# A change to a kernel

A Trainium2 kernel in raw Bass. Each change is traced through the code before it is run; then its result is given, and at the end why.

## The inputs

From the reference program:

~~~python
D_MODEL = 1024
BATCH = 1
SEQ = 512
DEPTH = 1
MEM_LEN = 256
HEAD_DIM = 64
N_DIFF_HEADS = 4
DIFF_V_DIM = 2 * HEAD_DIM
N_FOX_HEADS = 8
N_MEM_HEADS = 4
MEM_HEAD_DIM = D_MODEL // N_MEM_HEADS
D_FF = 4 * D_MODEL
N_BUCKETS = 32
MAX_DISTANCE = 128
Q_BLOCK = 128
EPS = 1e-6
DIFF_QK_W = N_DIFF_HEADS * 2 * HEAD_DIM
DIFF_V_W = N_DIFF_HEADS * DIFF_V_DIM
FOX_W = N_FOX_HEADS * HEAD_DIM
IN_SPLITS = [DIFF_QK_W, DIFF_QK_W, DIFF_V_W, FOX_W, FOX_W, FOX_W, N_FOX_HEADS, D_MODEL, D_MODEL]
IN_COLS = int(sum(IN_SPLITS))
IN_OFFSETS = [int(v) for v in np.cumsum(IN_SPLITS)[:-1]]
DEPTH_2 = 2
N_EVEN = (DEPTH_2 + 1) // 2
N_ODD = DEPTH_2 // 2
XA_HEADS = 4
XA_HEAD_DIM = D_MODEL // XA_HEADS
POOL_W = D_MODEL // 2
POOL_WINDOWS = (2, 4, 8, 16)
N_POOL_GROUPS = len(POOL_WINDOWS)
POOL_GROUP = POOL_W // N_POOL_GROUPS
CONV_W = D_MODEL // 2
CONV_K = 31
MLA_HEADS = 16
QK_NOPE = 64
QK_ROPE = 32
V_HEAD = 64
Q_LORA = 384
KV_LORA = 256
ROPE_THETA = 10000.0
D_FF_2 = 2816
def setup_inputs(seed=0):
    out = dict(first_inputs(seed))
    for name, value in second_inputs(seed + 1).items():
        if name != "x":
            out[name + "_2"] = value
    return out
def setup_inputs(seed=0):
    import zlib
    import numpy as np
    out = dict(_drawn_inputs(seed))
    spreads = {}
    factors = {'lambda_k1': 3.832,
     'lambda_q2': 4.063,
     'g_subln': 5.878,
     'g_mix': 3.012,
     'g_mem_q': 8.0,
     'g_mem_kv': 8.0,
     'g_mlp': 3.087,
     'norm_mix_g_2': 6.795,
     'norm_xa_g_2': 8.0,
     'norm_mem_g_2': 8.0,
     'norm_ffn_g_2': 5.169,
     'ffn_conv_b_2': 8.0,
     'pool_scale_2': 8.0,
     'conv_dw_b_2': 8.0,
     'conv_ln_g_2': 8.0,
     'conv_ln_b_2': 34.835,
     'mla_q_norm_g_2': 8.0,
     'mla_kv_norm_g_2': 8.0,
     'final_norm_g_2': 8.422}
    for name, (base, spread) in spreads.items():
        noise = np.random.default_rng([zlib.crc32(name.encode()), seed]).standard_normal(out[name].shape)
        drawn = base * np.exp(spread * noise) if base else spread * noise
        out[name] = __import__('jax').numpy.asarray(drawn.astype(out[name].dtype))
    for name, factor in factors.items():
        out[name] = (out[name] * factor).astype(out[name].dtype)
    return out
~~~

## The kernel

This version passes the check below. Parts that the changes do not touch are left out, as marked.

~~~python
from contextlib import ExitStack
import numpy as np
import concourse.bass as bass
from concourse import mybir
ALU = mybir.AluOpType
ACT = mybir.ActivationFunctionType
F32 = mybir.dt.float32
FR = mybir.dt.float32r
BF16 = mybir.dt.bfloat16
I32 = mybir.dt.int32
AX_X = mybir.AxisListType.X
P = 128
T = 512
TT = T // P
D = 1024
KD = D // P
MEM = 256
MT = MEM // P
# ... lines 19 to 23 left out
XA_HEADS = 4
# ... lines 25 to 32 left out
def constants():
    keep = np.zeros((P, P + 66), np.float32)
# ... lines 35 to 48 left out
class Ring:
    def __init__(self):
        self.who = []
        self.base = {}
    def add(self, name, who):
        self.base[name] = len(self.who)
        self.who += list(who)
    def done(self, g):
# ... lines 57 to 65 left out
def attention_events(name, heads, lag, extra):
    ev = []
    n = heads * TT
    pending = []
    for step in range(n + lag):
# ... lines 71 to 75 left out
        if pending and pending[0][0] <= step:
            h = pending.pop(0)[1]
            ev.append(("V", h, 0))
            if "M" in extra:
                ev.append(("M", h, 0))
        if step >= lag:
            h, i = divmod(step - lag, TT)
            ev.append(("T", h, i))
            if i == TT - 1:
                pending.append((step + 1, h))
    for _, h in pending:
        ev.append(("V", h, 0))
        if "M" in extra:
            ev.append(("M", h, 0))
    return ev
class Plan:
    def __init__(self):
        self.L = Ring()
        self.S = Ring()
        self.blocks = []
        self.block_end = []
        self.block_base = {}
        self.events = {}
    def weights(self, name, src, nk, cols, places, groups_each):
        self.block_base[name] = len(self.blocks)
# ... lines 101 to 103 left out
def make_plan():
    p = Plan()
    L, S = p.L, p.S
# ... lines 107 to 110 left out
    def feat(name, src, who, cols, row=0, nk=8, width=256, chunk=P):
        per = width // chunk
        L.add(name, who * (per * len(cols)))
        p.weights(name, src, nk, width, [(row, c) for c in cols], per)
# ... lines 115 to 144 left out
        p.events[name] = (ev, at)
    attention("diff", DIFF_HEADS, 3, "v", 2, extra="M")
    def gates(tag, col, out):
        for half in (0, 1):
# ... lines 149 to 171 left out
    def mlp(name, nf, up, up_who, down, second=None):
        L.base[name] = len(L.who)
        p.block_base[name] = len(p.blocks)
# ... lines 175 to 202 left out
    mlp("ffn0", FF2 // 256, [("ffn_w_up_2:0", FF2, "a"), ("ffn_w_up_2:0", 0, "v")], None, "ffn_w_down_2:0")
    a_norm()
    feat("dq", "mla_w_dq_dkv_2", "v", [0, 256])
    L.add("dq2", "vv")
    p.weights("dq2", "mla_w_dq_dkv_2", 8, 160, [(0, 512)], 2)
# ... lines 208 to 214 stand in the diff
        attention(f"mla{half}", 8, 3, "a", 1)
    feat("mla_o", "mla_w_o_2", "v", [0, 256, 512, 768])
    cross(2, "xa_wq_2:1", "xa_wkv_2:1", "xa_wo_2:1")
    a_norm()
    mlp("ffn1", FF2 // 256, [("ffn_w_up_2:1", FF2, "a"), ("ffn_w_up_2:1", 0, "v")], None, "ffn_w_down_2:1")
# ... lines 220 to 224 left out
ROUND = 12582912.0
TWO_PI = (6.28125, 2029 * 2.0 ** -20, 2 * np.pi - 6.28125 - 2029 * 2.0 ** -20)
PI32 = 3.1415925
TAPS = 4 * CONV_K
U = {"diff": 0, "fox": 16, "xa0": 48, "xa1": 64, "mla0": 80, "mla1": 112, "xa2": 144}
# ... lines 230 to 248 left out
def build(nc, A, out):
    plan = make_plan()
    L, S = plan.L, plan.S
    COL, NCOL = vector_columns()
# ... lines 253 to 265 left out
    def weight(name):
        name, _, layer = name.partition(":")
        a = A[name]
        return a[int(layer or 0)] if len(a.shape) == 3 else a
    with ExitStack() as ctx:
# ... lines 271 to 279 left out
        keep = sb("keep", [P, P + 66])
# ... lines 281 to 297 left out
        arena = sb("arena", [P, 22016])
        def ar(off, *shape):
            n = int(np.prod(shape))
            assert off + n <= 22016
            v = arena[:, off:off + n]
            if len(shape) == 2:
# ... lines 304 to 314 stand in the diff
        bias8, nck = ar(R0 + 12288, 4, T), ar(R0 + 14336, 2, T)
        merged, sg = ar(R0, 8, T), ar(R0 + 4096, 4, T)
        x_st = ar(R0, TT, D)
        once = ar(R0 + 4096, 768)
        v_st = ar(R0 + 4864, 4, P)
        rel = arena[0:32, R0 + 5376:R0 + 5380]
        lams = ar(R0 + 5400, 4, 64)
        rrow = arena[0:4, R0 + 5700:R0 + 6340]
        bias_up = ar(4096, 4, T)
        fz, fm, fe, flg, fone, fmin = (arena[0:8, o:o + T] for o in (0, 512, 1024, 1536, 2048, 2560))
        cum = sb("cum", [8, T])[:, :]
# ... lines 326 to 334 stand in the diff
        GW, UW = T + CONV_K - 1, T + 16
        gl, up_ = ar(R0, 4, GW), ar(R0 + 2168, 4, UW)
        cvt, sgb = ar(R0 + 4280, 4, T), ar(R0 + 6328, 2, T)
        pw_a, pw_b = ar(R0 + 7352, UW), ar(R0 + 7880, UW)
        pooled = ar(R0 + 8408, 4, T)
        pool_wt = ar(R0 + 10456, 4, P)
        ptmp = ar(R0 + 10968, 16)
# ... lines 342 to 351 stand in the diff
        ps_l = [ctx.enter_context(nc.psum_tensor(f"ps_l{i}", [P, T], F32)) for i in range(4)]
        ps_s = [ctx.enter_context(nc.psum_tensor(f"ps_s{i}", [P, T], F32)) for i in range(4)]
        ld_keep, ld_once, ld_vec, ld_x, ld_small = (sem(s) for s in ("ld_keep", "ld_once", "ld_vec", "ld_x", "ld_small"))
        ld_bias, ld_mem, ld_pw, ld_pos, st_out = (sem(s) for s in ("ld_bias", "ld_mem", "ld_pw", "ld_pos", "st_out"))
        w_loaded = [sem("w_loaded0"), sem("w_loaded1")]
        w_hi_made, w_lo_made = sem("w_hi_made"), sem("w_lo_made")
        l_full, s_full = sem("l_full"), sem("s_full")
        l_free = {"v": sem("l_free_v"), "a": sem("l_free_a")}
# ... lines 360 to 365 left out
        forget_m, forget_l, cum_ready = sem("forget_m"), sem("forget_l"), sem("cum_ready")
# ... lines 367 to 372 left out
        ang_r, sincos, c_sq, c_acc, c_rs, c_h, c_hi, c_lo = (
            sem(s) for s in ("ang_r", "sincos", "c_sq", "c_acc", "c_rs", "c_h", "c_hi", "c_lo"))
        rope_k, rope_q, kpe_put = sem("rope_k"), sem("rope_q"), sem("kpe_put")
        n_vec_dmas = sum((COL[v] + n // P - 1) // P - COL[v] // P + 1 for v, n in VECTORS)
        def wait_group(e, ring, g, i=None, dg=0):
            e.wait_ge(l_full if ring is L else s_full, lin(lambda r: g + 1 + r * dg, i))
        def wait_read(e, ring, g, i=None, dg=0):
            free = l_free if ring is L else s_free
            who = ring.who[g if i is None else g + dg * (i if isinstance(i, int) else 1)]
            e.wait_ge(free[who], lin(lambda r: ring.done(g + r * dg)[1], i))
# ... lines 383 to 385 left out
        def bank(ring, g):
            return (ps_l if ring is L else ps_s)[g % 4]
# ... lines 388 to 399 left out
        def _(sp):
# ... lines 401 to 412 left out
            for name, size in VECTORS:
                v = flat(name).rearrange("(r p) -> r p", p=P)
                r, n = COL[name], size // P
                done = 0
# ... lines 417 to 421 left out
            def load_block(b):
                src, nk, c, r0, c0 = plan.blocks[b]
                if b >= 2:
                    sp.wait_ge(w_hi_made, b - 1)
                    sp.wait_ge(w_lo_made, b - 1)
                w = weight(src)[r0:r0 + nk * P, c0:c0 + c].rearrange("(k p) c -> p k c", p=P)
                sp.dma_start(wview(w_raw, b % 2, nk, c), w).then_inc(w_loaded[b % 2], 16)
            def load_mem(c):
                m = A["mem"] if c == 0 else A["mem_2"]
                sp.dma_start(mem_st, m[0].rearrange("(t p) d -> p t d", p=P)).then_inc(ld_mem, 16)
            load_block(0)
            load_block(1)
            sp.wait_ge(setup_v, 3)
            wait_read(sp, S, S.base["table"])
            sp.dma_start(scratch, rrow).then_inc(ld_bias, 16)
            sp.wait_ge(ld_bias, 16)
# ... lines 438 to 440 left out
            BB = plan.block_base
            def load_range(b0, b1):
                for b in range(max(2, b0), b1):
                    load_block(b)
            load_range(0, BB["proj_b0"])
            wait_group(sp, L, plan.events["fox"][1]["V", FOX_HEADS - 1, 0])
            load_mem(0)
# ... lines 448 to 461 stand in the diff
            for j in range(8):
                wait_read(sp, L, L.base["out"] + j)
                sp.dma_start(out[0].rearrange("(t p) d -> p t d", p=P)[:, :, j * P:(j + 1) * P],
                             o_st[:, :, j * P:(j + 1) * P]).then_inc(st_out, 16)
            sp.wait_ge(st_out, 16 * 8)
        @block.gpsimd
        def _(pool):
# ... lines 469 to 477 left out
        def _(pe):
# ... lines 479 to 508 left out
            def tok(b, g, nk, c, xs, tiles):
                wait_block(b)
                h, l = wview(w_hi, b % 2, nk, c), wview(w_lo, b % 2, nk, c)
                for t in range(tiles):
                    claim(pe, L, g + t)
                    for k in range(nk):
                        xh, xl = xs(k)
                        q = slice(t * P, (t + 1) * P)
                        ins = mm3(bank(L, g + t)[:, 0:c], h[:, k, :], l[:, k, :], xh[:, q], xl[:, q],
                                  k == 0, k == nk - 1, swap=True)
                    ins.then_inc(l_full, 1)
            def xa(k):
# ... lines 521 to 559 left out
            stage("qk_a", xa, ready=h_ready(0))
            g = S.base["flip"]
            pe.wait_ge(ld_bias, 16 * 5)
            for h in range(DIFF_HEADS):
                claim(pe, S, g + h)
# ... lines 565 to 573 stand in the diff
            for k in range(KD):
# ... lines 575 to 580 stand in the diff
            for t in range(TT):
                ins = pe.transpose(bank(S, g)[:, 8 * t:8 * t + 8], cum[:, t * P:(t + 1) * P], ident[0:8, 0:8])
            ins.then_inc(s_full, 1)
            def attention(name, score, values, before=None, turned=None, subln=None, keys=None):
                ev, at = plan.events[name]
# ... lines 586 to 597 left out
            def causal_turn(ubase, buf):
                def turned(g, h, i):
                    claim(pe, L, g)
                    u = TT * h + i
                    pe.wait_ge(u_p, ubase + u + 1)
                    for k in range(i + 1):
                        ins = turn(bank(L, g)[:, k * P:(k + 1) * P], buf(h, i)[:, k * P:(k + 1) * P])
                    ins.then_inc(l_full, 1)
                return turned
            def causal_values(name, rows, vt):
                at = plan.events[name][1]
                def values(g, h):
# ... lines 610 to 617 stand in the diff
            def diff_score(g, h, i):
                if h == 0 and i == 0:
                    wait_read(pe, L, L.base["v_ab"] + 15)
                n = P * (i + 1)
                for s in (0, 1):
                    claim(pe, S, g + s)
                    r = slice(64 * s, 64 * s + 64)
                    pe.matmul(bank(S, g + s)[:, 0:n], qa[r, h, i * P:(i + 1) * P], ka[r, h, 0:n],
                              start=True, stop=True).then_inc(s_full, 1)
            def diff_subln(g, h):
                claim(pe, S, g)
                pe.wait_ge(sub_sq, h + 1)
# ... lines 630 to 636 stand in the diff
                    if half == 0:
                        wait_first()
# ... lines 639 to 655 left out
            attention("fox", fox_score,
                      causal_values("fox", lambda h: slice(64 * (h % 2), 64 * (h % 2) + 64),
                                    lambda h, k: vb[:, k, h * 64:(h + 1) * 64]),
                      turned=causal_turn(U["fox"], lambda h, i: s_buf[:, i, :]), keys=fox_keys)
            gates("b", lambda: wait_read(pe, L, plan.events["fox"][1]["V", FOX_HEADS - 1, 0]))
            stage("w_o", xa, ready=lambda k: pe.wait_ge(m_lo, k + 1))
# ... lines 662 to 674 left out
            def cross(c, k_norm):
# ... lines 676 to 690 left out
                def turned(g, h, i):
                    claim(pe, L, g)
                    u = TT * h + i
                    pe.wait_ge(u_p, U[f"xa{c}"] + u + 1)
# ... lines 695 to 697 left out
                def values(g, h):
                    wait_read(pe, L, at["T", h, TT - 1])
                    for d in (0, 1):
# ... lines 701 to 707 stand in the diff
                    wait_read(pe, L, at["V", k // 2, 0] + k % 2)
                stage(f"xo{c}", xa, ready=o_ready)
            def mlp(name, nf, n_up, k_norm, lo_base):
                b0, g0 = plan.block_base[name], L.base[name]
# ... lines 712 to 776 left out
            for half in (0, 1):
                for j in (0, 1):
                    feat(plan.block_base[f"uq{half}{j}"], L.base[f"uq{half}{j}"], 3, 384, xa,
                         (lambda k: pe.wait_ge(c_lo, k + 1)), chunks=[(96 * q, 96) for q in range(4)])
                b, g = plan.block_base[f"uk{half}"], L.base[f"uk{half}"]
                wait_block(b)
                pe.wait_ge(c_lo, 5)
# ... lines 784 to 799 left out
                        ins = mm3(o, vh_, vl_, xh[:, q], xl[:, q], k == 0, k == 1, swap=True)
                    ins.then_inc(l_full, 1)
# ... lines 802 to 809 stand in the diff
                attention(f"mla{half}", score,
                          causal_values(f"mla{half}", lambda h: slice(64 * (h % 2), 64 * (h % 2) + 64),
                                        lambda h, k: vh[:, k, h * 64:(h + 1) * 64]),
                          turned=causal_turn(U[f"mla{half}"], lambda h, i: s_buf[:, i, :]))
            def mo_ready(k):
                half, h = (0, 2 * k + 1) if k < 4 else (1, 2 * (k - 4) + 1)
                wait_read(pe, L, plan.events[f"mla{half}"][1]["V", h, 0])
# ... lines 817 to 828 left out
        def _(act):
# ... lines 830 to 837 left out
            def step(ins):
                steps[0] += 1
                ins.then_inc(a_step, 1)
            def sync():
                act.wait_ge(a_step, steps[0])
# ... lines 843 to 883 left out
            def norm_rstd(k):
# ... lines 885 to 887 left out
                act.activation(rst, bank(S, g)[:, :], ACT.Ln, bias=eps_col).then_inc(s_free["a"], 1)
                wait_read(act, S, g)
                act.activation(rst, rst, ACT.Exp, scale=-0.5).then_inc(n_rstd, 1)
            def norm_hi(k, between=()):
                for n in range(KD):
                    act.wait_ge(n_h, 8 * k + n + 1)
                    act.activation(A_hi[:, n, :], h32[:, n % 2, :], ACT.Copy).then_inc(n_hi, 1)
# ... lines 895 to 899 left out
            norm_hi(0)
            act.wait_ge(setup_v, 9)
# ... lines 902 to 916 stand in the diff
                    u = plan.events[name][1]
                    if h >= 2:
                        act.wait_ge(l_full, u["V", h - 2, 0] + (2 if name[0] == "x" else 1))
# ... lines 920 to 928 stand in the diff
                g = at[kind, h, i]
                if kind == "S":
                    n = P * (i + 1)
# ... lines 932 to 938 stand in the diff
                    tc(g, h, i)
                if kind == "V":
# ... lines 941 to 944 left out
                if kind == "M":
                    wait_group(act, S, g)
                    act.activation(nck[:, h % 2, :], bank(S, g)[:, :], ACT.Ln, bias=eps_col).then_inc(s_free["a"], 1)
                    wait_read(act, S, g)
                    act.activation(nck[:, h % 2, :], nck[:, h % 2, :], ACT.Exp, scale=-0.5).then_inc(sub_rs, 1)
                    wait_read(act, L, at["V", h, 0])
                    act.activation(B_hi[:, h, :], bias8[:, h, :], ACT.Copy).then_inc(o_hi, 1)
            def mem_rstd(c):
                act.wait_ge(ld_mem, 16 * (c + 1))
                for t in range(MT):
                    act.activation(mem_junk, mem_st[:, t, :], ACT.Square, accum_out=mem_s[:, t:t + 1])\
                        .then_inc(mem_ss, 1)
                    act.wait_ge(mem_ss, (MT + 1) * c + t + 1)
                act.activation(mem_s[:, 2:4], mem_s[:, 0:2], ACT.Ln, bias=eps_col, scale=1.0 / D).then_inc(mem_ss, 1)
                act.wait_ge(mem_ss, (MT + 1) * (c + 1))
                act.activation(mem_s[:, 4:6], mem_s[:, 2:4], ACT.Exp, scale=-0.5).then_inc(mem_rs, 1)
# ... lines 961 to 974 left out
            for kind, h, i in ev:
# ... lines 976 to 984 left out
                if kind == "V":
# ... lines 986 to 989 left out
                    act.activation(B_hi[r, h // 2, :], bank(L, g)[r, :], ACT.Copy).then_inc(o_hi, 1)
# ... lines 991 to 994 left out
            for n in range(KD):
                act.wait_ge(m_ready, n + 1)
                act.activation(A_hi[:, n, :], merged[:, n, :], ACT.Copy).then_inc(m_hi, 1)
# ... lines 998 to 1008 left out
            def cross(c, k_norm, after):
                if c != 1:
                    mem_keys(c)
                norm_rstd(k_norm)
                norm_hi(k_norm, [mem_values(c, v) for v in range(2 if c == 1 else 0, 4)])
# ... lines 1014 to 1022 stand in the diff
                    if kind == "S":
                        u = TT * h + i
                        act.wait_ge(u_nm, NM[f"xa{c}"] + u + 1)
# ... lines 1026 to 1031 left out
                    if kind == "V":
                        for d in (0, 1):
                            wait_group(act, L, g + d)
                            act.activation(A_hi[:, 2 * h + d, :], bank(L, g + d)[:, :], ACT.Copy).then_inc(o_hi, 1)
                hi_and_squares(f"xo{c}", 4, after)
            def mlp_up(f, b, g, ub, hb, i=None):
                for c in (0, 1):
                    wait_group(act, L, g + c, i, 20)
                    act.activation(r32[:, c, :], bank(L, g + c)[:, :], ACT.Relu).then_inc(l_free["a"], 1)
                hi(b + 2, i, 4)
                for c in (0, 1):
                    act.wait_ge(up_f, lin(lambda r: ub + 2 * f + c + 1 + 4 * r, i))
                    act.activation(B_hi[:, 2 * (f % 2) + c, :], f32[:, c, :], ACT.Copy).then_inc(up_hi, 1)
# ... lines 1045 to 1047 left out
            def mlp(k_norm, after):
# ... lines 1049 to 1139 left out
            for q in range(4):
                act.wait_ge(ln_y, q + 1)
                act.activation(ly[:, q, :], cvt[:, q, :], ACT.Silu,
                               bias=cols[:, COL["conv_ln_b_2"] + q:COL["conv_ln_b_2"] + q + 1]).then_inc(ln_s, 1)
            for q in range(4):
                act.wait_ge(ln_s, q + 1)
                act.activation(A_hi[:, q, :], ly[:, q, :], ACT.Copy).then_inc(yb_hi, 1)
# ... lines 1147 to 1152 left out
            act.wait_ge(ang_r, 1)
            act.activation(sinT[64:96, :], sinT[64:96, :], ACT.Sin).then_inc(sincos, 1)
            act.wait_ge(ang_r, 2)
            act.activation(cosT[64:96, :], cosT[64:96, :], ACT.Sin).then_inc(sincos, 1)
            just_hi("dq", 2)
            hi(plan.block_base["dq2"] + 2)
            for n in range(5):
                wait_read(act, L, L.base["dq"] + n)
# ... lines 1161 to 1164 left out
            for j in (0, 1):
                wait_group(act, S, g + j)
                act.activation(crst[:, j, :], bank(S, g + j)[:, :], ACT.Ln, bias=eps_col).then_inc(s_free["a"], 1)
                wait_read(act, S, g + j)
                act.activation(crst[:, j, :], crst[:, j, :], ACT.Exp, scale=-0.5).then_inc(c_rs, 1)
# ... lines 1170 to 1185 stand in the diff
                    act.activation(kh[0:64, q, :], bank(L, g + q)[0:64, :], ACT.Copy).then_inc(l_free["a"], 1)
                for t in range(TT):
                    wait_group(act, L, g + 8 + t)
                    act.activation(vh[:, t, :], bank(L, g + 8 + t)[:, :], ACT.Copy).then_inc(l_free["a"], 1)
                hi(plan.block_base[f"uk{half}"] + 2)
# ... lines 1191 to 1193 left out
                for kind, h, i in ev:
# ... lines 1195 to 1205 left out
                    if kind == "V":
                        r = slice(64 * (h % 2), 64 * (h % 2) + 64)
                        wait_group(act, L, g)
                        dst = A_hi if half else B_hi
                        act.activation(dst[r, h // 2, :], bank(L, g)[r, :], ACT.Copy).then_inc(o_hi, 1)
# ... lines 1211 to 1222 left out
        def _(dve):
            steps = [0]
            def step(ins):
                steps[0] += 1
                ins.then_inc(v_step, 1)
                return steps[0]
            def sync():
                dve.wait_ge(v_step, steps[0])
# ... lines 1231 to 1316 left out
            dve.tensor_scalar(fmin, fz, 0.0, None, ALU.min).then_inc(forget_m, 1)
            dve.tensor_scalar(fone, fz, -1.0, None, ALU.mult).then_inc(forget_m, 1)
            dve.wait_ge(forget_m, 2)
            dve.tensor_tensor(fm, fz, fone, ALU.min).then_inc(forget_m, 1)
            dve.wait_ge(forget_m, 3)
            step(dve.memset(fone, 1.0))
            dve.wait_ge(forget_l, 2)
            step(dve.tensor_tensor(fmin, fmin, flg, ALU.subtract))
            sync()
            dve.tensor_tensor_scan(cum, fone, fmin, 0.0, ALU.mult, ALU.add).then_inc(cum_ready, 1)
            g = S.base["cum"]
            wait_group(dve, S, g)
            dve.tensor_scalar(ck8, bank(S, g)[:, 0:TT * 8], 8.0, None, ALU.mult).then_inc(s_free["v"], 1)
            dve.tensor_scalar(cum, cum, -8.0, None, ALU.mult).then_inc(cum_ready, 1)
            ev, at = plan.events["diff"]
            def combine(h, i):
                n = P * (i + 1)
                u = 2 * (TT * h + i)
                dve.wait_ge(u_exp, u + 2)
                a, b = u % 8, u % 8 + 1
# ... lines 1337 to 1343 stand in the diff
                                         op1=ALU.add).then_inc(u_p, 1)
            for kind, h, i in ev:
                g = at[kind, h, i]
                n = P * (i + 1)
                if kind == "S":
                    for s in (0, 1):
                        u = 2 * (TT * h + i) + s
# ... lines 1351 to 1357 stand in the diff
                        u = 2 * (TT * h + i) + s
                        wait_read(dve, S, g + s)
                        dve.tensor_scalar(nm[:, u % 8:u % 8 + 1], mx[:, u % 8:u % 8 + 1], -0.125, None, ALU.mult)\
# ... lines 1361 to 1365 left out
                if kind == "M":
# ... lines 1367 to 1369 left out
                    dve.scalar_tensor_tensor(out=bias8[:, h, :], in0=bank(L, gv)[:, :], scalar=g08,
                                             in1=nck[:, h % 2, :], op0=ALU.mult, op1=ALU.mult)\
                        .then_inc(l_free["v"], 1)
# ... lines 1373 to 1376 left out
            def gates(tag, half):
                g = L.base[f"proj_{tag}{half}"]
                for j in range(4):
# ... lines 1380 to 1382 left out
                    dst = merged[:, n, :] if tag == "a" else s_buf[:, j, :]
# ... lines 1384 to 1430 left out
            def half_values(name, hi_t, lo_t):
                def values(g, h):
# ... lines 1433 to 1435 left out
                    dve.tensor_tensor(lo_t[r, h // 2, :], bank(L, g)[r, :], hi_t[r, h // 2, :].bitcast(F32),
                                      ALU.subtract).then_inc(l_free["v"], 1)
                return values
            walk("fox", FOX_HEADS, fox_scores, lambda h, i: dve.wait_ge(u_exp, 32 + TT * h + i + 1),
# ... lines 1440 to 1447 left out
            gates("b", 1)
            for n in range(KD):
# ... lines 1450 to 1461 stand in the diff
                    wait_group(dve, L, g + n // 2)
                    dve.wait_ge(mem_hi, 8 * c + 2 * (n // 2) + 2)
                    o = slice(MEM * (n % 2), MEM * (n % 2) + MEM)
                    ins = dve.scalar_tensor_tensor(
# ... lines 1466 to 1468 left out
                    if n % 2:
                        ins.then_inc(l_free["v"], 1)
                        if c == 1:
                            taps(4)
            def cross(c, k_norm, after):
# ... lines 1474 to 1485 left out
                def values(g, h):
                    for d in (0, 1):
                        wait_group(dve, L, g + d)
                        dve.wait_ge(o_hi, OH[name] + 2 * h + d + 1)
# ... lines 1490 to 1496 stand in the diff
                b = L.base["mlp"]
                nf, ub = FF1 // 256, UPB["mlp"]
                def up(f, g, i=None):
                    for c in (0, 1):
# ... lines 1501 to 1503 left out
                        dve.tensor_tensor(f32[:, c, :], r32[:, c, :], r32[:, c, :], ALU.mult).then_inc(up_f, 1)
# ... lines 1505 to 1546 left out
            def taps(count):
                for k in range(tap_n[0], min(tap_n[0] + count, TAPS)):
# ... lines 1549 to 1553 left out
                    else:
                        dve.wait_ge(tap, k - 1)
                        ins = dve.scalar_tensor_tensor(out=cvt[:, q, :], in0=gl[:, q, j:j + T], scalar=w,
# ... lines 1557 to 1559 left out
            for q, w in enumerate(WINDOWS):
                wait_read(dve, L, L.base["pool_u"] + q)
                src, st, d = up_[:, q, :], 0, 1
                for n in range(q + 1):
                    st += d
                    dst = (pw_a, pw_b)[n % 2]
                    step(dve.tensor_tensor(dst[:, st:UW], src[:, st:UW], src[:, st - d:UW - d], ALU.add))
                    sync()
                    src, d = dst, 2 * d
# ... lines 1569 to 1611 left out
            def ffn(name, layer, k_norm, after):
# ... lines 1613 to 1619 left out
                def up(f, g, i=None):
# ... lines 1621 to 1632 left out
                    for c in (0, 1):
# ... lines 1634 to 1638 left out
                        dve.tensor_tensor(f32[:, c, :], bank(L, g + 2 + c)[:, :], sl[:, c, :], ALU.mult)\
                            .then_inc(l_free["v"], 1)
# ... lines 1641 to 1646 left out
                def down(g, i=None):
                    for n in range(KD):
                        wait_group(dve, L, g + n, i, 24)
                        dve.tensor_tensor(x[:, n, :], bank(L, g + n)[:, :], x[:, n, :], ALU.add)\
                            .then_inc(l_free["v"], 1)
# ... lines 1652 to 1661 left out
                        down(g + 4, i)
                rep(dve, (nf - 1) // 2, body)
# ... lines 1664 to 1718 stand in the diff
                gcol = col("mla_q_norm_g_2", n) if j == 0 else col("mla_kv_norm_g_2", n - 3)
                dve.scalar_tensor_tensor(out=cc[:, n, :], in0=cc[:, n, :], scalar=gcol, in1=crst[:, j, :],
                                         op0=ALU.mult, op1=ALU.mult).then_inc(c_h, 1)
            for n in range(5):
# ... lines 1723 to 1736 stand in the diff
                    u, n = TT * h + i, P * (i + 1)
                    wait_group(dve, S, g)
                    step(dve.reduce_max(mx[:, u % 8:u % 8 + 1], bank(S, g)[:, 0:n], AX_X))
                    sync()
                    dve.tensor_scalar(nm[:, u % 8:u % 8 + 1], mx[:, u % 8:u % 8 + 1], -96.0 ** -0.5, None, ALU.mult)\
                        .then_inc(u_nm, 1)
                walk(name, 8, scores, lambda h, i, at=at: wait_read(dve, S, at["S", h, i]), s_buf,
# ... lines 1744 to 1773 left out
~~~

## The check

Each version is built for the chip and then run in the instruction-level simulator with its race detector on. The run must end, and the outputs must be finite and agree with the reference within bounds. A version can fail by a data race, a semaphore race, a deadlock, NaN or inf, wrong values, a read of memory that it has not written, or a refusal by the build. The simulator fills memory that was never written with NaN and refuses most reads of bytes that still belong to an earlier tile.

## Change 1, to the kernel above

~~~diff
--- before.py
+++ after.py
@@ -208,7 +208,7 @@
     S.add("c_norm", "aa")
     for half in (0, 1):
         for j in (0, 1):
-            L.add(f"uq{half}{j}", "v" * 4)
+            L.add(f"uq{half}{j}", "a" * 4)
             p.weights(f"uq{half}{j}", "mla_w_uq_2", 3, 384, [(0, 768 * half + 384 * j)], 4)
         L.add(f"uk{half}", "a" * 12)
         p.weights(f"uk{half}", "mla_w_ukv_2", 2, 1024, [(0, 1024 * half)], 12)
@@ -304,11 +304,12 @@
                 v = v.rearrange("p (a b) -> p a b", a=shape[0])
             return v
         sq, acc, rst, h32 = ar(0, 2, T), ar(1024, T), ar(1536, T), ar(2048, 2, T)
-        s_buf = ar(0, 8, T)
-        PT_OFF = [0, 512, 896, 1152]
-        def pt(h, k, q0, n):
-            o = 4096 + 1280 * (h % 2) + PT_OFF[k] + q0 - P * k
-            return arena[:, o:o + n]
+        s_buf = ar(0, 4, T)
+        def s_diff(i, s):
+            o = P * (i * (i + 1)) + s * P * (i + 1)
+            return arena[:, o:o + P * (i + 1)]
+        def pt(h):
+            return ar(2560 + 2048 * (h % 2), TT, T)
         R0 = 6656
         qa, ka, va = ar(R0, 4, T), ar(R0 + 2048, 4, T), ar(R0 + 4096, 4, T)
         qb, kb, vb = ar(R0 + 6144, 4, T), ar(R0 + 8192, 4, T), ar(R0 + 10240, 4, T)
@@ -326,9 +327,8 @@
         kT, qT, vM = ar(R0 + 2168, 8, MEM), ar(R0 + 4280, 8, T), ar(R0 + 8952, 2, D)
         mem_st, mem_junk = ar(R0 + 6328, 2, D), ar(R0 + 11512, D)
         p_x = ar(0, 4, MEM)
-        def ptx(h, m, q0, n):
-            o = 4096 + 1024 * (h % 2) + 512 * m + q0
-            return arena[:, o:o + n]
+        def ptx(h):
+            return ar(4096 + 1024 * (h % 2), MT, T)
         r32, f32 = ar(R0, 2, T), ar(R0 + 1024, 2, T)
         gp = ar(R0 + 2048, 2, T + 2)
         cv, sl = ar(R0 + 3200, 2, T), ar(R0 + 4224, 2, T)
@@ -342,10 +342,10 @@
         lmu, lrs, ly = ar(R0 + 11000, T), ar(R0 + 12536, T), ar(R0 + 13048, 4, T)
         qh, kh, vh = ar(R0, 8, T), ar(R0 + 4096, 8, T), ar(R0 + 8192, 4, T)
         cosT, sinT = ar(R0 + 10240, T), ar(R0 + 10752, T)
-        kpe, rop, rsh = ar(R0 + 11264, T), ar(R0 + 11776, 2, T), ar(R0 + 12800, 2, T)
+        kpe, rsh = ar(R0 + 11264, T), ar(R0 + 11776, 4, T)
         cc = ar(R0, 5, T)
-        posi = arena[:, R0 + 4096:R0 + 4608].bitcast(I32)
-        ang, nrn = ar(R0 + 4608, T), ar(R0 + 5120, T)
+        posi = arena[:, R0 + 7680:R0 + 8192].bitcast(I32)
+        ang, nrn = ar(R0 + 8192, T), ar(R0 + 8704, T)
         cacc = ar(R0 + 5632, 2, T)
         crst = ar(R0 + 6656, 2, T)
         o_st = ar(R0, TT, D)
@@ -448,14 +448,14 @@
             load_range(BB["proj_b0"], BB["mlp"] + 3)
             wait_group(sp, L, L.base["mlp"])
             sp.dma_start(pool_wt, A["pool_w_2"][0].rearrange("g p d -> p g d")).then_inc(ld_pw, 16)
-            load_range(BB["mlp"] + 3, BB["pc_out_a"] + 1)
+            load_range(BB["mlp"] + 3, BB["pc_out_a"] + 2)
             wait_group(sp, L, L.base["pool_w"] + 3)
             sp.wait_ge(glu_r, 4)
             load_mem(1)
-            load_range(BB["pc_out_a"] + 1, BB["dq"] + 2)
-            wait_read(sp, L, L.base["dq"] - 1)
+            load_range(BB["pc_out_a"] + 2, BB["xo1"] + 2)
+            wait_group(sp, L, plan.events["xa1"][1]["V", XA_HEADS - 1, 0] + 1)
             sp.dma_start(posi[64:96, :], A["positions_2"].to_broadcast([32, T])).then_inc(ld_pos, 16)
-            load_range(BB["dq"] + 2, BB["mla_o"] + 2)
+            load_range(BB["xo1"] + 2, BB["mla_o"] + 2)
             wait_group(sp, L, plan.events["mla1"][1]["V", 7, 0])
             load_mem(2)
             load_range(BB["mla_o"] + 2, NB)
@@ -565,9 +565,6 @@
                 pe.matmul(bank(S, g + h)[:, :], once[:, 0:P], bias_up[:, h, :], start=True, stop=True)\
                     .then_inc(s_full, 1)
             stage("qk_b", xa)
-            b, g = plan.block_base["v_ab"], L.base["v_ab"]
-            for j in range(4):
-                tok(b + j, g + 4 * j, 8, 256, xa, TT)
             g = S.base["forget"]
             claim(pe, S, g)
             pe.wait_ge(setup_v, 5)
@@ -575,6 +572,9 @@
                 ins = mm3(bank(S, g)[0:8, :], wf_hi[:, k, :], wf_lo[:, k, :], A_hi[:, k, :], A_lo[:, k, :],
                           k == 0, k == KD - 1)
             ins.then_inc(s_full, 1)
+            b, g = plan.block_base["v_ab"], L.base["v_ab"]
+            for j in range(4):
+                tok(b + j, g + 4 * j, 8, 256, xa, TT)
             g = S.base["cum"]
             claim(pe, S, g)
             pe.wait_ge(cum_ready, 1)
@@ -610,8 +610,7 @@
                     claim(pe, L, g)
                     wait_read(pe, L, at["T", h, TT - 1])
                     for k in range(TT):
-                        n = T - k * P
-                        ins = pe.matmul(bank(L, g)[rows(h), k * P:T], vt(h, k), pt(h, k, k * P, n),
+                        ins = pe.matmul(bank(L, g)[rows(h), k * P:T], vt(h, k), pt(h)[:, k, k * P:T],
                                         start=k == 0, stop=k == TT - 1)
                     ins.then_inc(l_full, 1)
                 return values
@@ -630,7 +629,7 @@
                 pe.matmul(bank(S, g)[:, :], avg[128][:, :], nck[:, h % 2, :], start=True, stop=True)\
                     .then_inc(s_full, 1)
             attention("diff", diff_score, causal_values("diff", lambda h: slice(0, P), lambda h, k: va[:, k, h * P:(h + 1) * P]),
-                      turned=causal_turn(U["diff"], lambda h, i: s_buf[:, 2 * (i % 4), :]), subln=diff_subln)
+                      turned=causal_turn(U["diff"], lambda h, i: s_diff(i, 0)), subln=diff_subln)
             def gates(tag, wait_first):
                 for half in (0, 1):
                     stage(f"gate_{tag}{half}", xa, nb=2)
@@ -701,7 +700,7 @@
                         claim(pe, L, g + d)
                         for m in range(MT):
                             ins = pe.matmul(bank(L, g + d)[:, :], vM[:, m, h * 256 + d * P:h * 256 + (d + 1) * P],
-                                            ptx(h, m, 0, T), start=m == 0, stop=m == MT - 1)
+                                            ptx(h)[:, m, :], start=m == 0, stop=m == MT - 1)
                         ins.then_inc(l_full, 1)
                 attention(f"xa{c}", score, values, turned=turned)
                 def o_ready(k):
@@ -802,8 +801,8 @@
                 at = plan.events[f"mla{half}"][1]
                 def score(g, h, i, half=half):
                     if i == 0:
-                        pe.wait_ge(rope_q, 8 * half + h + 1)
-                        pe.wait_ge(kpe_put, 8 * half + h + 1)
+                        pe.wait_ge(rope_q, 2 * half + h // 4 + 1)
+                        pe.wait_ge(kpe_put, half + 1)
                     if h == 0 and i == 0:
                         wait_read(pe, L, L.base[f"uk{half}"] + 11)
                     masked_score(g, i, [(qh[0:96, h, i * P:(i + 1) * P], kh[0:96, h, :])])
@@ -902,15 +901,15 @@
             act.activation(lam_t[:, 2:4], lam_t[:, 0:2], ACT.Exp).then_inc(setup_a, 1)
             block_copies("qk_a", 4, 2, lambda j: qa[:, j, :] if j < 4 else ka[:, j - 4, :])
             block_copies("qk_b", 4, 2, lambda j: qb[:, j, :] if j < 4 else kb[:, j - 4, :])
+            act.wait_ge(forget_m, 3)
+            act.activation(fe, fm, ACT.Exp).then_inc(forget_l, 1)
+            act.wait_ge(forget_l, 1)
+            act.activation(flg, fe, ACT.Ln, bias=1.0).then_inc(forget_l, 1)
             def v_dst(j):
                 blk, t = divmod(j, 4)
                 v = va if blk < 2 else vb
                 return v[:, t, 256 * (blk % 2):256 * (blk % 2) + 256]
             block_copies("v_ab", 4, 4, v_dst, cols=256)
-            act.wait_ge(forget_m, 3)
-            act.activation(fe, fm, ACT.Exp).then_inc(forget_l, 1)
-            act.wait_ge(forget_l, 1)
-            act.activation(flg, fe, ACT.Ln, bias=1.0).then_inc(forget_l, 1)
             def turned_copy(name, pt_):
                 def t(g, h, i):
                     wait_group(act, L, g)
@@ -920,9 +919,8 @@
                     pt_(g, h, i)
                 return t
             def causal_copy(g, h, i):
-                for k in range(i + 1):
-                    ins = act.activation(pt(h, k, i * P, P), bank(L, g)[:, k * P:(k + 1) * P], ACT.Copy)
-                ins.then_inc(l_free["a"], 1)
+                tiles = bank(L, g)[:, 0:(i + 1) * P].rearrange("p (k q) -> p k q", q=P)
+                act.activation(pt(h)[:, 0:i + 1, i * P:(i + 1) * P], tiles, ACT.Copy).then_inc(l_free["a"], 1)
             ev, at = plan.events["diff"]
             tc = turned_copy("diff", causal_copy)
             for kind, h, i in ev:
@@ -932,7 +930,7 @@
                     for s in (0, 1):
                         u = 2 * (TT * h + i) + s
                         act.wait_ge(u_nm, NM["diff"] + u + 1)
-                        b_ = s_buf[:, 2 * (i % 4) + s, 0:n]
+                        b_ = s_diff(i, s)
                         act.activation(b_, b_, ACT.Exp, bias=nm[:, u % 8:u % 8 + 1], scale=0.125,
                                        accum_out=ls[:, u % 8:u % 8 + 1]).then_inc(u_exp, 1)
                 if kind == "T":
@@ -1014,9 +1012,8 @@
                 block_copies(f"xq{c}", 4, 2, lambda j: qT[:, j, :])
                 ev, at = plan.events[f"xa{c}"]
                 def copy(g, h, i):
-                    for m in range(MT):
-                        ins = act.activation(ptx(h, m, i * P, P), bank(L, g)[:, m * P:(m + 1) * P], ACT.Copy)
-                    ins.then_inc(l_free["a"], 1)
+                    tiles = bank(L, g)[:, 0:MEM].rearrange("p (m q) -> p m q", q=P)
+                    act.activation(ptx(h)[:, :, i * P:(i + 1) * P], tiles, ACT.Copy).then_inc(l_free["a"], 1)
                 tc = turned_copy(f"xa{c}", copy)
                 for kind, h, i in ev:
                     g = at[kind, h, i]
@@ -1170,16 +1167,17 @@
             for n in range(5):
                 act.wait_ge(c_h, n + 1)
                 act.activation(A_hi[:, n, :], cc[:, n, :], ACT.Copy).then_inc(c_hi, 1)
-            act.wait_ge(rope_k, 1)
             for half in (0, 1):
-                if half:
-                    wait_group(act, L, plan.events["mla0"][1]["V", 7, 0])
-                for h in range(8):
-                    if half == 0 and h == 0:
-                        act.wait_ge(c_lo, 5)
-                    act.activation(kh[64:96, h, :], kpe[64:96, :], ACT.Copy).then_inc(kpe_put, 1)
                 for j in (0, 1):
+                    g = L.base[f"uq{half}{j}"]
+                    for q in range(4):
+                        wait_group(act, L, g + q)
+                        act.activation(qh[0:96, 4 * j + q, :], bank(L, g + q)[0:96, :], ACT.Copy)\
+                            .then_inc(l_free["a"], 1)
                     hi(plan.block_base[f"uq{half}{j}"] + 2)
+                act.wait_ge(rope_k, 1)
+                act.activation(kh[64:96, :, :], kpe[64:96, :].unsqueeze(1).broadcast_to((32, 8, T)), ACT.Copy)\
+                    .then_inc(kpe_put, 1)
                 g = L.base[f"uk{half}"]
                 for q in range(8):
                     wait_group(act, L, g + q)
@@ -1337,7 +1335,7 @@
                 step(dve.reciprocal(rl[:, a:a + 2], ls[:, a:a + 2]))
                 sync()
                 step(dve.tensor_tensor(rl[:, b:b + 1], rl[:, b:b + 1], lam_neg, ALU.mult))
-                p1, p2 = s_buf[:, 2 * i, 0:n], s_buf[:, 2 * i + 1, 0:n]
+                p1, p2 = s_diff(i, 0), s_diff(i, 1)
                 step(dve.tensor_scalar(p1, p1, rl[:, a:a + 1], None, ALU.mult))
                 sync()
                 dve.scalar_tensor_tensor(out=p1, in0=p2, scalar=rl[:, b:b + 1], in1=p1, op0=ALU.mult,
@@ -1351,7 +1349,7 @@
                         wait_group(dve, S, g + s)
                         if h:
                             wait_group(dve, L, at["T", h - 1, i])
-                        dve.tensor_tensor_reduce(s_buf[:, 2 * i + s, 0:n], bank(S, g + s)[:, 0:n],
+                        dve.tensor_tensor_reduce(s_diff(i, s), bank(S, g + s)[:, 0:n],
                                                  bias8[:, h, T - n:T], 1.0, -3e38, ALU.add, ALU.max,
                                                  mx[:, u % 8:u % 8 + 1]).then_inc(s_free["v"], 1)
                     for s in (0, 1):
@@ -1450,12 +1448,45 @@
                 dve.wait_ge(m_hi, n + 1)
                 dve.tensor_tensor(A_lo[:, n, :], merged[:, n, :], A_hi[:, n, :].bitcast(F32), ALU.subtract)\
                     .then_inc(m_lo, 1)
-            def residual(g, k):
+            r = slice(64, 96)
+            def angle_steps():
+                dve.wait_ge(ld_pos, 16)
+                step(dve.tensor_copy(ang[r, :], posi[r, :]))
+                sync()
+                yield
+                step(dve.tensor_scalar(ang[r, :], ang[r, :], keep[r, P + 64:P + 65], None, ALU.mult))
+                sync()
+                yield
+                for dst, quarter, shift in ((sinT, 0.0, 0.0), (cosT, 0.25, float(np.pi / 2))):
+                    step(dve.tensor_scalar(nrn[r, :], ang[r, :], float(np.float32(1 / (2 * np.pi))), quarter,
+                                           ALU.mult, ALU.add))
+                    sync()
+                    step(dve.tensor_scalar(nrn[r, :], nrn[r, :], ROUND, None, ALU.add))
+                    sync()
+                    yield
+                    step(dve.tensor_scalar(nrn[r, :], nrn[r, :], -ROUND, None, ALU.add))
+                    sync()
+                    src = ang
+                    for part in TWO_PI:
+                        step(dve.scalar_tensor_tensor(out=dst[r, :], in0=nrn[r, :], scalar=-float(part),
+                                                      in1=src[r, :], op0=ALU.mult, op1=ALU.add))
+                        sync()
+                        src = dst
+                        if part != TWO_PI[1]:
+                            yield
+                    step(dve.tensor_scalar(dst[r, :], dst[r, :], shift, PI32, ALU.add, ALU.min))
+                    sync()
+                    dve.tensor_scalar(dst[r, :], dst[r, :], -PI32, None, ALU.max).then_inc(ang_r, 1)
+            def residual(g, k, fill=iter(())):
                 def add(n):
+                    if n:
+                        next(fill, None)
                     wait_group(dve, L, g + n)
                     dve.tensor_tensor(x[:, n, :], bank(L, g + n)[:, :], x[:, n, :], ALU.add).then_inc(l_free["v"], 1)
                 wait_read(dve, L, g - 1)
                 with_acc(k, add)
+                for _ in fill:
+                    pass
             def mem_keys(c):
                 g = L.base[f"memT{c}"]
                 for n in range(KD):
@@ -1490,7 +1521,7 @@
                         dve.tensor_tensor(A_lo[:, 2 * h + d, :], bank(L, g + d)[:, :],
                                           A_hi[:, 2 * h + d, :].bitcast(F32), ALU.subtract).then_inc(l_free["v"], 1)
                 walk(name, XA_HEADS, scores, lambda h, i: wait_read(dve, S, at["S", h, i]), p_x, lambda i: MEM, values)
-                residual(L.base[f"xo{c}"], after)
+                residual(L.base[f"xo{c}"], after, *([angle_steps()] if c == 1 else []))
             residual(L.base["w_o"], 1)
             cross(0, 1, 2)
             def mlp():
@@ -1664,55 +1695,31 @@
                 residual(b + 4 + 12 * (nf - 1), after)
             ffn("ffn0", 0, 6, 7)
             norm_h(7)
-            r = slice(64, 96)
-            dve.wait_ge(ld_pos, 16)
-            step(dve.tensor_copy(ang[r, :], posi[r, :]))
-            sync()
-            step(dve.tensor_scalar(ang[r, :], ang[r, :], keep[r, P + 64:P + 65], None, ALU.mult))
-            sync()
-            def reduced(dst, quarter, shift):
-                step(dve.tensor_scalar(nrn[r, :], ang[r, :], float(np.float32(1 / (2 * np.pi))), quarter,
-                                       ALU.mult, ALU.add))
-                sync()
-                step(dve.tensor_scalar(nrn[r, :], nrn[r, :], ROUND, None, ALU.add))
-                sync()
-                step(dve.tensor_scalar(nrn[r, :], nrn[r, :], -ROUND, None, ALU.add))
-                sync()
-                src = ang
-                for part in TWO_PI:
-                    step(dve.scalar_tensor_tensor(out=dst[r, :], in0=nrn[r, :], scalar=-float(part), in1=src[r, :],
-                                                  op0=ALU.mult, op1=ALU.add))
-                    sync()
-                    src = dst
-                step(dve.tensor_scalar(dst[r, :], dst[r, :], shift, PI32, ALU.add, ALU.min))
-                sync()
-                dve.tensor_scalar(dst[r, :], dst[r, :], -PI32, None, ALU.max).then_inc(ang_r, 1)
-            reduced(sinT, 0.0, 0.0)
-            reduced(cosT, 0.25, float(np.pi / 2))
             for n in range(5):
                 wait_group(dve, L, L.base["dq"] + n)
                 dve.tensor_copy(cc[:, n, :], bank(L, L.base["dq"] + n)[:, :]).then_inc(l_free["v"], 1)
-            g = L.base["dq2"] + 1
-            wait_group(dve, L, g)
-            dve.tensor_copy(kpe[r, :], bank(L, g)[0:32, :]).then_inc(l_free["v"], 1)
             for a, n, first in ((0, 1, True), (0, 2, False), (1, 4, True)):
                 dve.wait_ge(c_sq, n + 1)
                 if n == 2:
                     dve.wait_ge(c_acc, 1)
                 other = h32[:, (n - 1) % 2, :] if first else cacc[:, a, :]
                 dve.tensor_tensor(cacc[:, a, :], other, h32[:, n % 2, :], ALU.add).then_inc(c_acc, 1)
+            g = L.base["dq2"] + 1
+            wait_group(dve, L, g)
+            dve.tensor_copy(kpe[r, :], bank(L, g)[0:32, :]).then_inc(l_free["v"], 1)
             dve.wait_ge(sincos, 2)
             step(dve.tensor_scalar(sinT[r, :], sinT[r, :], keep[r, P + 65:P + 66], None, ALU.mult))
             SWAP = [16 + q for q in range(16)] + list(range(16))
-            def rope(v, j, done):
-                step(dve.stream_shuffle(rsh[r, j, :], v, SWAP))
-                step(dve.tensor_tensor(rop[r, j, :], v, cosT[r, :], ALU.mult))
+            def rope(v, n, done):
+                turned = rsh[r, 0:n, :]
+                cos, sin = (t[r, :].unsqueeze(1).broadcast_to((32, n, T)) for t in (cosT, sinT))
+                step(dve.stream_shuffle(turned, v, SWAP))
                 sync()
-                step(dve.tensor_tensor(rsh[r, j, :], rsh[r, j, :], sinT[r, :], ALU.mult))
+                step(dve.tensor_tensor(v, v, cos, ALU.mult))
+                step(dve.tensor_tensor(turned, turned, sin, ALU.mult))
                 sync()
-                dve.tensor_tensor(v, rop[r, j, :], rsh[r, j, :], ALU.add).then_inc(done, 1)
+                dve.tensor_tensor(v, v, turned, ALU.add).then_inc(done, 1)
             wait_read(dve, L, g)
-            rope(kpe[r, :], 0, rope_k)
             for n in range(5):
                 j = n // 3
                 dve.wait_ge(c_rs, j + 1)
@@ -1723,14 +1730,15 @@
                 dve.wait_ge(c_hi, n + 1)
                 dve.tensor_tensor(A_lo[:, n, :], cc[:, n, :], A_hi[:, n, :].bitcast(F32), ALU.subtract)\
                     .then_inc(c_lo, 1)
-            dve.wait_ge(c_lo, 5)
+            rope(kpe[r, :].unsqueeze(1), 1, rope_k)
             for half in (0, 1):
-                for q in range(8):
-                    g = L.base[f"uq{half}0"] + q
-                    wait_group(dve, L, g)
-                    dve.tensor_copy(qh[0:96, q, :], bank(L, g)[0:96, :]).then_inc(l_free["v"], 1)
-                    wait_read(dve, L, g)
-                    rope(qh[r, q, :], q % 2, rope_q)
+                for j in (0, 1):
+                    wait_read(dve, L, L.base[f"uq{half}{j}"] + 3)
+                    if j or half:
+                        dve.wait_ge(rope_q, 2 * half + j)
+                    else:
+                        dve.wait_ge(rope_k, 1)
+                    rope(qh[r, 4 * j:4 * j + 4, :], 4, rope_q)
                 name = f"mla{half}"
                 at = plan.events[name][1]
                 def scores(g, h, i):
~~~

### Trace

1. Hunks in order.
 - Plan: the `uq` groups of ring L change reader from "v" to "a".
 - Arena: `s_buf` shrinks to 4 rows, `s_diff(i, s)` is new, and `pt(h)` and `ptx(h)` become whole tiles. `rop` goes, `rsh` gets 4 rows, and `posi`, `ang`, `nrn` move.
 - SP: one more block is loaded before `load_mem(1)`, and `posi` is loaded after the last V of `xa1`.
 - PE: `forget` goes before `v_ab`, operands follow the new views, and the `rope_q` and `kpe_put` thresholds change.
 - ACT: forget Exp and Ln go before the `v_ab` copies, turned tiles are copied in one instruction, and ACT writes `qh` and copies `kpe` once per half.
 - DVE: diff uses `s_diff`, angle steps are spread through the residual of `xo1`, `rope` is batched and works in place, and `dve.wait_ge(c_lo, 5)` goes.

2. Do the new diff tiles collide? `s_diff`: i=0 gives 0 and 128, i=1 gives 256 and 512, i=2 gives 768 and 1152, i=3 gives 1536 and 2048, ending at 2560. `pt(0)` is 2560..4608 and `pt(1)` is 4608..6656, which is exactly R0. They are disjoint.

3. Is every element of `pt` written before V reads it? The copy at i writes `[:, 0:i+1, i*P:(i+1)*P]`; V reads `pt(h)[:, k, k*P:T]`. For k=0, i=0..3 cover 0..512. For k=2, i=2,3 cover 256..512. For k=3, i=3 covers 384..512. All are written. Input and output are both [P, i+1, P], and ACT may read PSUM. Reuse at h=2 is held by the `l_full` wait on `u["V", h - 2, 0]`.

4. Does `pt(0)` at 2560 hit older tenants? `fmin` (2560..3072) is read by DVE's scan before any diff score, and T copies depend on those scores. After norm 0, `h32[:,1]` is rewritten only in norms and in the `c_sq` squares, all of which follow every diff and fox V. `bias_up` (4096..6144) is read by PE before the T groups, and matmuls complete in program order by the Trainium skill's TensorE page. Closed.

5. Fox writes `s_buf` rows of 512, row 0 covering `s_diff(0,*)` and `s_diff(1,0)`. DVE has by then waited for the last diff V, which PE issues after all turns. No overlap in time.

6. `ptx(h)` is 4096..5120 and 5120..6144. The copy fills both m rows for i=0..3, so V reads only written data. Gates use `s_buf[:, j, :]` with j at most 3, which fits four rows.

7. Forget move: does a cycle arise? PE forget needs `A_hi`, `A_lo`, `setup_v` 5 and an S bank, none from `v_ab`. ACT waits `forget_m` 3, then copies `v_ab`; PE waits for `cum_ready` only after issuing `v_ab`. The DVE lines just before are left out. Nothing printed closes a cycle.

8. SP order. Block pc_out_a+1 needs `w_hi_made` of pc_out_a, so block pc_out_a-1 must be converted before `load_mem(1)`. The plan order around it is left out; no printed line makes that conversion need the memory. Blocks xo1 and xo1+1 precede the wait on the last V of `xa1`, and that V needs no later block.

9. `posi` at R0+7680..8192 lies inside `qT` (R0+4280..8376). The DMA waits for the final V group, after every score read. `nrn` (R0+8704..9216), `cosT` and `sinT` (R0+10240..11264) meet `vM` (R0+8952..11000), also finished by then. `ffn0` temporaries end at R0+5248, so the angles survive to the `Sin` calls.

10. Generator count: two yields, then three per table, eight in all. `add` advances it seven times for n=1..7 and the final `for _ in fill` drains it. Both `ang_r` increments are issued. The arithmetic is that of the old code.

11. MLA tenants. `cc` is R0..R0+2560: `cc[3]` at R0+1536..2048, `cc[4]` at R0+2048..2560. `qh` starts at R0 too, so `qh[3]` is exactly `cc[3]` and `qh[4]` exactly `cc[4]`. Who orders the new writer after the last reader?

12. The readers: ACT reads `cc[:, n, :]` in its `c_hi` copies. DVE reads `cc[:, n, :]` in `A_lo[:, n, :] = cc - A_hi`, raising `c_lo` to n+1. For n=3 the read covers R0+1536..2048, and only `c_lo` 4 reports it finished; n=4 needs `c_lo` 5.

13. The writer: for half 0, j=0, q=3, ACT runs `wait_group(act, L, g + q)` and writes `qh[0:96, 3, :]`. That group comes from `feat(..., 3, 384, ...)` with `lambda k: pe.wait_ge(c_lo, k + 1)`. With nk=3, k is 0, 1, 2, so PE has seen `c_lo` 3 only. `pe.wait_ge(c_lo, 5)` stands later, before `uk0`.

14. Could another wait carry `c_lo` 4 to ACT? `claim` on the `uq` banks needs earlier L groups read: the `dq` and `dq2` reads by DVE come before the `c_lo` loop, and `uq00` itself is read by ACT. `hi(...)` follows weight loads. `act.wait_ge(rope_k, 1)`, which would imply `c_lo` 5 through `rope(kpe...)` after the loop, is placed after both j loops. The old guards were `dve.wait_ge(c_lo, 5)` before DVE's own `qh` copies and ACT's wait of 5 before `kpe_put`; both are removed.

15. So ACT's write of `qh[3]` on partitions 0..95 and DVE's read of `cc[3]` are unordered. The same holds for `qh[4]`, q=0 of j=1, against DVE's n=4 read. In time the four groups of matmuls probably give DVE room, so values would probably be right, yet no semaphore joins the two.

16. Remaining MLA places. `kh[64:96]` over `cacc` and `crst` waits `rope_k`, issued after DVE's last use of `crst`. `rsh` ends at R0+13824, inside the arena, and its reuse is guarded by `rope_q` at 2*half+j, or by `rope_k` for the first batch. In `rope`, the shuffle is synced before `v` is overwritten. PE's `rope_q` threshold is 1 for h=0..3 and 2 for h=4..7 in half 0, matching one increment per batch. Half 1 writes `qh` after ACT's V copy of head 7, hence after PE's last score.

17. Weighing: layout, coverage, angle generator and batched rope hold on the printed lines. The fault found is the lost order between DVE's reads of `cc[3]`, `cc[4]` and ACT's new writes of `qh[3]`, `qh[4]`. It exists on every schedule as a missing edge. The residual doubt is the unprinted body of PE's `feat` and the plan order of step 8. The forecast is a data race in SBUF reported at the first `uq00` copies.

Verdict before the run: it fails with a data race (chance of passing: 21 in 100).

### Result

The version failed with a data race.

~~~text
RaceCondition: Single-core race (core 0)
WRITE(arena) without proper synchronization with prior op READ(arena) which is DVE instruction #1396, but this WRITE is only synchronized with DVE instructions through #1395.
Prior Instruction I-17716 : DVE TensorTensor wait:S[c_hi]>=4 out=[dt.float32r@a_lo_set+1536:[[4096, 128], [1, 512]]] in=[dt.float32@arena_set+8192:[[22016, 128], [1, 512]], dt.float32@a_hi_set+1536:[[4096, 128], [1, 512]]] op=AluOpType.subtract  update:S[c_lo]++1
Current Instruction I-13689 : ACT Activation wait:S[l_full]>=594 out=[dt.float32@arena_set+8192:[[22016, 96], [1, 512]]] in=[dt.float32@ps_l1_set:[[512, 96], [1, 512]], 0, 1, 0] func=ActivationFunctionType.Copy  update:S[l_free_a]++1
~~~

## Trying a fix

Step 15 found this fault. The message's DVE subtract #1396 waits `c_hi` 4 and reads 512 columns from 8192, which is `cc[3]` at R0+1536; ACT's copy from `ps_l1` writes 96 partitions of `qh[3]` there and is ordered only through #1395. ACT needs `c_lo` 5, which also covers `cc[4]`.

~~~diff
--- before.py
+++ after.py
@@ -1168,4 +1168,5 @@
                 act.wait_ge(c_h, n + 1)
                 act.activation(A_hi[:, n, :], cc[:, n, :], ACT.Copy).then_inc(c_hi, 1)
+            act.wait_ge(c_lo, 5)
             for half in (0, 1):
                 for j in (0, 1):
~~~

DVE raises `c_lo` to 5 after its fifth read of `cc`, so every ACT write of `qh` follows all five reads. No cycle arises: by then ACT has issued all `c_rs` and `c_hi` increments that the DVE loop waits for, and the first `rope` comes after that loop. No space or count changes. What remains is a later fault hidden by this stop, in the batched `rope`, the broadcast `kpe` copy or half 1; the printed waits there appear to hold. Chance of passing: 87 in 100.

The patched version passed the check.

The run confirms that the missing wait was the reported fault and that no second one was hidden in the simulated order; the patched version was not run on a chip. The patch cures the fault. `cc[4]` had no message of its own. The copy to `qh[3]` by itself needs only `c_lo` 4; the count of 5 is needed for `qh[4]`. The wait also holds back the copies of `qh[0]` to `qh[2]`, which PE's `c_lo` 3 already covers; placed before the copy of q=3 in the first batch, it would keep that overlap.

## Why change 1 failed

The rule that decides the case is that a semaphore wait vouches only for what its count covers: `l_full` carried PE's view of `c_lo`, and no more, to ACT. In the passing kernel DVE wrote `qh` itself after `dve.wait_ge(c_lo, 5)`, so both the reads and the writes were on one engine with the full count between them.

The Trainium skill's Architecture page says engines run in parallel and synchronise only through semaphores, so the hazard is real on a chip. PE's four groups of matmuls probably leave DVE time to finish, so actual damage is unclear (not run).

The trace in hindsight. Steps 11 to 14 decided it, and their account of DVE's reads holds. The eight yields of step 10 are confirmed by recounting. Step 8 rested on the left-out plan order, step 14 on the unprinted body of `feat`, and step 9 on printed views alone. The message settles the doubt about `feat`: DVE was ordered only up to the read before the one of `cc[3]`. The patched version passes with the same new layout, forget order, SP order and batched rope, which fits the closings of steps 2 to 10 and 16.

To carry over. When a write to an aliased buffer moves to another engine, list the old occupant's last reads and check that, before each write, the new writer's waits reach the count that covers the reads of those bytes; here a three-chunk matmul vouched for `c_lo` 3, while the fourth and fifth rows need 4 and 5.
